# A change to a kernel

A Trainium2 kernel in raw Bass. Each change is traced through the code before it is run; then its result is given, and at the end why.

## The inputs

From the reference program:

~~~python
D_MODEL = 1024
BATCH = 1
SEQ = 512
DEPTH = 1
N_MEM = 256
GDN_HEADS = 8
GDN_DK = 128
GDN_DV = 128
GDN_KW = GDN_HEADS * GDN_DK
GDN_VW = GDN_HEADS * GDN_DV
SHORT_CONV = 4
CHUNK = 64
CONV_CH = D_MODEL
CONV_WIDTH = 31
XATTN_HEADS = 4
XATTN_HD = D_MODEL // XATTN_HEADS
D_FF = 2816
QKV_W = 2 * GDN_KW + GDN_VW
IN_SIZES = (QKV_W, GDN_VW, GDN_HEADS, GDN_HEADS, 2 * CONV_CH, 2 * D_MODEL)
IN_WIDTH = QKV_W + GDN_VW + 2 * GDN_HEADS + 2 * CONV_CH + 2 * D_MODEL
DN_ALPHA = (2 * DEPTH) ** 0.25
DN_BETA = (8 * DEPTH) ** -0.25
LN_EPS = 1e-5
RMS_EPS = 1e-6
_first_inputs = first_inputs
_narrow_inputs = first_inputs
D_MIX = 2 * D_MODEL
SSD_WIDTH = D_MIX // 2
SSD_HEAD_DIM = 64
SSD_HEADS = SSD_WIDTH // SSD_HEAD_DIM
SSD_GROUPS = 2
SSD_HPG = SSD_HEADS // SSD_GROUPS
SSD_STATE = 128
SSD_CONV = 5
SSD_CHUNK = 64
XBC_WIDTH = SSD_WIDTH + 2 * SSD_GROUPS * SSD_STATE
HG_WIDTH = D_MIX - SSD_WIDTH
HG_EXPAND = 128
HG_HEADS = HG_WIDTH // HG_EXPAND
HG_DK = HG_EXPAND
def setup_inputs(seed=0):
    out = dict(first_inputs(seed))
    for name, value in second_inputs(seed + 1).items():
        if name != "x":
            out[name + "_2"] = value
    for name, value in third_inputs(seed + 2).items():
        if name != "x":
            out[name + "_3"] = value
    return out
def setup_inputs(seed=0):
    import zlib
    import numpy as np
    out = dict(_drawn_inputs(seed))
    spreads = {}
    factors = {'d_skip_2': 62.518, 'e_sgu_ln_b_3': 2.696}
    for name, (base, spread) in spreads.items():
        noise = np.random.default_rng([zlib.crc32(name.encode()), seed]).standard_normal(out[name].shape)
        drawn = base * np.exp(spread * noise) if base else spread * noise
        out[name] = __import__('jax').numpy.asarray(drawn.astype(out[name].dtype))
    for name, factor in factors.items():
        out[name] = (out[name] * factor).astype(out[name].dtype)
    return out
~~~

## The kernel

This version passes the check below. Parts that the changes do not touch are left out, as marked.

~~~python
import math
from contextlib import ExitStack
from itertools import zip_longest
import concourse.bass as bass
from concourse import mybir
F32 = mybir.dt.float32
U32 = mybir.dt.uint32
ALU = mybir.AluOpType
ACT = mybir.ActivationFunctionType
AX = mybir.AxisListType.X
MUL, ADD, SUB, MAX, MIN = ALU.mult, ALU.add, ALU.subtract, ALU.max, ALU.min
TOK = 512
NT = 4
D = 1024
# ... lines 15 to 37 left out
        self.dry, self.at, self.count = True, {}, {}
# ... lines 39 to 44 left out
        self.at[step] = (sem, self.count[sem.name])
# ... lines 46 to 52 left out
class Engine:
    def __init__(self, name, eng, at):
        self.name, self.e, self.at, self.seen, self.latest = name, eng, at, {}, (None, 0)
# ... lines 56 to 65 left out
    def wait_ge(self, sem, value):
        if sem is not None and self.seen.get(sem.name, 0) < value:
            self.seen[sem.name] = value
            self.e.wait_ge(sem, value)
    def inc(self, sem, *step):
        self.at.add(sem, 1, step)
        self.latest = self.at.at[step]
        return sem
    def also(self, *step):
        self.at.at[step] = self.latest
# ... lines 76 to 84 left out
        self.i, self.user, self.of, self.order, self.before = {}, {}, {}, [], {}
        self.turn = tuple(range(self.n))
    def take(self, *step, among=None):
        among = tuple(among or self.turn)
        i = self.i.get(among, 0)
        k, self.i[among] = among[i % len(among)], i + 1
        before = self.user.get(k)
        self.user[k], self.of[step], self.before[step] = step, k, before
        self.order.append((step, k, before))
        return k, before
# ... lines 95 to 105 left out
    def __init__(self, name, W, c0, nf, nk, X, ready, tok=False, among=None, seven=None):
        self.among, self.seven = among, seven
        self.name, self.W, self.c0, self.nf, self.nk, self.X, self.ready = name, W, c0, nf, nk, X, ready
# ... lines 109 to 125 left out
def assemble(nc, ctx, io, out):
    at = Marks()
    def sb(name, shape):
        return ctx.enter_context(nc.sbuf_tensor(name, shape, F32))
    sem = {}
# ... lines 131 to 142 left out
    T = [sb(f"tmp{i}", [128, 516])[:, :] for i in range(8)]
    t512 = [t[:, 0:TOK] for t in T]
# ... lines 145 to 147 left out
    PS = [ctx.enter_context(nc.psum_tensor(f"ps{i}", [128, 512], F32))[:, :] for i in range(8)]
    banks, weights, sets = Turns(8), Turns(4), Turns(2)
# ... lines 150 to 158 left out
    def par(name, k=0):
        return params[:, PCOL[name] + k:PCOL[name] + k + 1]
# ... lines 161 to 166 left out
    ident, ones = const("ident"), const("ones")
    def bank(*step):
        return PS[banks.of.get(step, 0)]
# ... lines 170 to 233 left out
        n, (S, first, _, _) = min(8, g.nk - kg) // 2, g.seven
# ... lines 235 to 238 left out
    def pe_seven(pe, g, j, kg=0):
# ... lines 240 to 242 left out
        n, w, S, _ = seven_room(g, j, kg)
# ... lines 244 to 254 left out
        def sums(q):
# ... lines 256 to 269 left out
        pe.wait_ge(*at("sums", *step))
# ... lines 271 to 279 left out
    def act_seven(a, g, j, kg=0):
        step = (g.name, j, kg)
        before = sets.before.get(step)
# ... lines 283 to 286 left out
        a.copy(first, bank("seven", 0, *step)[:, 0:256]).then_inc(
            a.inc(sem["act", "dense"], "out", "seven", 0, *step), 1)
    def dve_seven_weights(v, g, j, kg=0):
        s, step = sem["dve", "dense"], (g.name, j, kg)
        before = sets.before.get(step)
# ... lines 292 to 294 left out
        _, ((a11, a12), (a21, a22)), S, _ = seven_room(g, j, kg)
        v.tt(S[0], a21, a22, ADD).then_inc(v.inc(s, "sum 0", *step), 1)
        v.tt(S[2], a21, a11, SUB).then_inc(v.inc(s, "sum 2", *step), 1)
# ... lines 298 to 300 left out
        v.tt(S[3], a12, S[1], SUB).then_inc(v.inc(s, "sums", *step), 1)
    def dve_halves(v, key, X, XS, m, ready):
# ... lines 303 to 307 left out
        v.tt(a, x[:, 1:2, :].broadcast_to([128, 2, 256]), x[:, 0:4:3, :], SUB).then_inc(
            v.inc(s, "halves 1", *key, m), 1)
        v.wait_ge(*at("halves 1", *key, m))
        v.tt(b[:, 0, :], x[:, 3, :], a[:, 0, :], SUB).then_inc(v.inc(s, "halves 2", *key, m), 1)
        v.wait_ge(*at("halves 2", *key, m))
        v.tt(b[:, 1, :], x[:, 2, :], b[:, 0, :], SUB).then_inc(v.inc(s, "halves", *key, m), 1)
# ... lines 314 to 336 left out
        for (g, j, kg), slot, before in weights.order:
# ... lines 338 to 353 left out
    def pe_sum(pe, name, aps, ready, lhsT=None):
        b, before = banks.take(*name)
        if before:
            pe.wait_ge(*at("out", *before))
        for k, a in enumerate(aps):
            pe.wait_ge(*at(*ready[k]))
            i = pe.mm(PS[b][:, 0:a.shape[1]], ones if lhsT is None else lhsT, a, start=k == 0, stop=k == len(aps) - 1)
        i.then_inc(pe.inc(sem["pe", "norm"], "mm", *name), 1)
    def pe_squares(pe, name, nt):
        b, before = banks.take("squares", name)
        if before:
            pe.wait_ge(*at("out", *before))
        for k in range(nt):
            pe.wait_ge(*at("square", name, k))
            pe.mm(PS[b], ones, t512[1 + k % 3], start=k == 0, stop=k == nt - 1).then_inc(
                pe.inc(sem["pe", "norm"], "mm", "squares", name, k), 1)
    def dve_total(v, name, k, X, ready):
        v.wait_ge(*at(*ready, k))
        if k > 1:
            v.wait_ge(*at("total", name, k - 1))
        if k:
            v.tt(t512[5], t512[5] if k > 1 else X(0), X(k), ADD).then_inc(v.inc(sem["dve", "norm"], "total", name, k), 1)
    def dve_total_squares(v, name, k):
        v.wait_ge(*at("square", name, k))
        if k > 1:
            v.wait_ge(*at("square total", name, k - 1))
# ... lines 380 to 386 stand in the diff
        a.wait_ge(*at(*ready, k))
        if k >= 3:
            a.wait_ge(*(at("square total", name, max(1, k - 3)) if total else at("mm", "squares", name, k - 3)))
        a.act(t512[1 + k % 3], X(k), ACT.Square).then_inc(a.inc(sem["act", "norm"], "square", name, k), 1)
    def act_squares(a, name, X, ready, nt, total=False):
        for k in range(nt):
# ... lines 393 to 419 stand in the diff
            a.wait_ge(*at("scaled", name, k))
# ... lines 421 to 435 stand in the diff
        if bias is not None:
            for k in range(nt):
                a.wait_ge(*at("scaled", name, k))
                a.act(out(k), out(k), ACT.Identity, bias=bias(k), scale=scale(k)).then_inc(
# ... lines 440 to 452 stand in the diff
        for c in range(NT):
            t = pe.mm(PS[b][:, 4 * i + c:4 * i + c + 1], sq[:, c * 128:(c + 1) * 128], ones[:, 0:1], start=True, stop=True)
        t.then_inc(pe.inc(sem["pe", "norm"], "mm", "head sums", name, i), 1)
    def dve_head_root(v, name, n, last, scale, eps):
        v.wait_ge(*at("mm", "head sums", name, last))
        v.ts(HR[:, 0:n], bank("head sums", name)[:, 0:n], scale, eps, MUL, ADD).then_inc(
            v.inc(sem["dve", "norm"], "out", "head sums", name), 1)
    def act_head_root(a, name, n):
        a.wait_ge(*at("out", "head sums", name))
        a.act(HR[:, 0:n], HR[:, 0:n], ACT.Sqrt).then_inc(a.inc(sem["act", "norm"], "head root", name), 1)
    def dve_head_rstd(v, name, n):
        v.wait_ge(*at("head root", name))
        v.recip(HR[:, 0:n], HR[:, 0:n]).then_inc(v.inc(sem["dve", "norm"], "head rstd", name), 1)
    def pe_head_spread(pe, name, i):
        b, before = banks.take("head", name, i)
        if before:
            pe.wait_ge(*at("out", *before))
        pe.wait_ge(*at("head rstd", name))
        for c in range(NT):
            t = pe.mm(PS[b][:, c * 128:(c + 1) * 128], HR[:, 4 * i + c:4 * i + c + 1].broadcast_to([128, 128]), ident,
                      start=True, stop=True)
        t.then_inc(pe.inc(sem["pe", "norm"], "mm", "head", name, i), 1)
    def dve_conv(v, s, step, out, src, taps, w, bias=None):
        v.ts(out, src[:, 0:TOK], w(0), bias if bias is not None else 0.0, MUL, ADD).then_inc(
            v.inc(s, "tap", 0, *step), 1)
        for j in range(1, taps):
            v.wait_ge(*at("tap", j - 1, *step))
            v.stt(out, src[:, j:j + TOK], w(j), out, MUL, ADD).then_inc(v.inc(s, "tap", j, *step), 1)
        v.also(*step)
    def act_softplus(a, s, name, x, tmp):
        a.act(tmp, x, ACT.Abs).then_inc(a.inc(s, "abs", name), 1)
        a.wait_ge(*at("abs", name))
        a.act(tmp, tmp, ACT.Exp, scale=-1.0).then_inc(a.inc(s, "exp", name), 1)
        a.wait_ge(*at("exp", name))
        a.act(tmp, tmp, ACT.Ln, bias=1.0).then_inc(a.inc(s, "log", name), 1)
    X = mem(0, 8)
# ... lines 489 to 500 left out
    FFN = {"ffn1": ffn_gemms("ffn1", 1, ("x0",)), "ffn2": ffn_gemms("ffn2", 2, ("ln", "ln3"))}
    def ffn_steps(name):
        g, u, d = FFN[name]
        both = [(p, j, 0) for j in range(0, 22, 2) for p in (g, u)]
# ... lines 505 to 526 left out
    def dve_ffn(v, name, ready, total, aside=iter(())):
# ... lines 528 to 575 left out
    def dve_seven_residual(v, g, j, room, ready, total):
# ... lines 577 to 581 left out
        v.stt(two_of(X, j), two_of(X, j), ALPHA, mem(room[0], 2).ap, MUL, ADD).then_inc(
# ... lines 583 to 586 left out
    def dve_residual(v, name, ready, total, fs=range(8)):
        for f in fs:
            v.wait_ge(*at(*ready, f))
            v.wait_ge(*at("mm", name, f))
            v.stt(X(f), X(f), ALPHA, bank(name, f), MUL, ADD).then_inc(v.inc(sem["dve", "dense"], "out", name, f), 1)
# ... lines 592 to 640 left out
    def act_inverse(a, s, name, Dm, DT, n=4):
        yield
        a.wait_ge(*at("mm", "inv d", 1, *name))
        a.copy(Dm[:, 0:n * 128], bank("inv d", 1, *name)[:, 0:n * 128]).then_inc(
            a.inc(s, "out", "inv d", 1, *name), 1)
        yield
        for m in LEVELS[1:]:
            if m > 2:
                a.wait_ge(*at("mm", "inv t", m, *name))
                a.copy(DT[:, 0:n * 128], bank("inv t", m, *name)[:, 0:n * 128]).then_inc(
# ... lines 651 to 655 left out
    def start_inverse(v, s, name, MT, DT, fwd, n=4):
        v.tt(c3(DT), c3(MT), mid(const(("a" if fwd else "b") + "1"), n), MUL).then_inc(v.inc(s, "inv first", *name), 1)
        v.wait_ge(*at("inv first", *name))
        v.tt(c3(DT), mid(ident, n), c3(DT), SUB).then_inc(v.inc(s, "inv start", *name), 1)
    def dve_inverse(v, s, name, x, Dm, DT, fwd, n=4):
# ... lines 661 to 664 left out
        for m in LEVELS[1:]:
# ... lines 666 to 678 left out
            if m < 64:
                o = halves(Dm[:, 0:w], m, h)
                v.wait_ge(*at("out", "inv d" if m == 2 else "inv y", m // 2, *name))
                v.tt(o, o, halves(b[:, 0:w], m, h), SUB).then_inc(v.inc(s, "out", "inv y", m, *name), 1)
# ... lines 683 to 721 left out
    mcol = lambda k: md[:, k:k + 1]
# ... lines 723 to 737 left out
        b, before = banks.take("mod")
# ... lines 739 to 757 left out
        b, before = banks.take("head sums", "qk", among=(0,))
# ... lines 759 to 779 left out
        b, before = banks.take("head sums", "o1")
# ... lines 781 to 857 left out
    def dve_mixers(v):
# ... lines 859 to 863 left out
        def conv31(f):
            v.wait_ge(*at("out", "glu lin", f))
            v.wait_ge(*at("cp pad"))
            dve_conv(v, s, ("conv31", f), Yc(f), Cp(f), 31, lambda j: par("conv_dw_w", 8 * j + f),
                     bias=par("conv_dw_b", f))
# ... lines 869 to 884 left out
        def scaled(i):
# ... lines 886 to 979 left out
        b, before = banks.take("gdn e", c)
# ... lines 981 to 1130 left out
    def act_gdn_steps(a, c):
        s = sem["act", "gdn"]
        ts_ = slice(c * 128, (c + 1) * 128)
        for half in range(2):
# ... lines 1135 to 1138 left out
            a.copy(vn_at.ap[:, hs, :], c3(bank("gdn vn", c, half))).then_inc(a.inc(s, "out", "gdn vn", c, half), 1)
            yield
            a.wait_ge(*at("mm", "gdn o", c, half))
            a.copy(O1.ap[:, hs, ts_], c3(bank("gdn o", c, half))).then_inc(a.inc(s, "out", "gdn o", c, half), 1)
# ... lines 1143 to 1195 left out
    def dve_gdn(v):
        def out(f, b):
            v.wait_ge(*at("out", f"gc{f // 2}", f % 2))
            v.wait_ge(*at("mm", "conv out", f))
            v.stt(YC(f), b, par("b_conv_out", f), GC(f), ADD, MUL).then_inc(
# ... lines 1201 to 1219 left out
    def act_xattn_keys(a, fs):
        after(a, "mix")
        for f in fs:
            a.wait_ge(*at("mm", "xk", f))
            a.copy(KT(f), bank("xk", f)[:, 0:256]).then_inc(a.inc(sem["act", "xattn"], "out", "xk", f), 1)
# ... lines 1225 to 1267 left out
    def act_xattn(a):
# ... lines 1269 to 1272 left out
        for t in range(NT):
            mx, ssum = xsm.ap[:, 0, t * 8:t * 8 + 4], xsm.ap[:, 0, t * 8 + 4:t * 8 + 8]
            a.wait_ge(*at("score max", t))
            for h in range(4):
                a.act(E.ap[:, t, h * 256:(h + 1) * 256], bank("scores", t, h // 2)[:, (h % 2) * 256:(h % 2) * 256 + 256],
                      ACT.Exp, bias=mx[:, h:h + 1], scale=XSC, accum_out=ssum[:, h:h + 1]).then_inc(
# ... lines 1279 to 1281 left out
        for j in range(0, 1024, 256):
            for t in range(2):
                a.wait_ge(*at("mm", "xv", t, j))
                a.copy(VM.ap[:, t, j:j + 256], bank("xv", t, j)[:, 0:256]).then_inc(a.inc(s, "out", "xv", t, j), 1)
        for f in range(8):
            a.wait_ge(*at("mm", "probs", f))
            a.copy(PT(f), bank("probs", f)).then_inc(a.inc(s, "out", "probs", f), 1)
        for f in range(8):
            a.wait_ge(*at("mm", "xo in", f))
            a.copy(O2(f), bank("xo in", f)).then_inc(a.inc(s, "out", "xo in", f), 1)
# ... lines 1292 to 1294 left out
    def dve_xattn(v):
# ... lines 1296 to 1299 left out
        for m in range(4):
            dve_halves(v, ("xattn x",), X, ATT, m, ("ln", "ln2"))
        dve_seven_weights(v, *steps[1])
        for n in range(4):
            g, j = steps[n]
            dve_seven_out(v, g, j, 0, 10240 + TOK * j)
            for f in (j, j + 1):
                v.also("out", "xq", f)
            if n < 2:
                dve_seven_weights(v, *steps[n + 2])
        for t in range(NT):
# ... lines 1311 to 1316 left out
            v.ts(mx, mx, -XSC, None, MUL).then_inc(v.inc(s, "score max", t), 1)
# ... lines 1318 to 1327 left out
        for n in range(4, 8):
            dve_seven_residual(v, *steps[n], (34944, used), ("ln", "ln2"), "ln3")
# ... lines 1330 to 1334 left out
    H = mem(4352, 8)
    h2 = ("rms", "b2 in")
# ... lines 1337 to 1342 left out
    MO = mem(33024, 1, 1024)(0)
    G_up = [Gemm(f"up{i}", io["w_up_2"], 2048 * i, 16, 8, H, ("rms", "b2 mlp"), seven=(*MS2, MX, ("mlp x",)))
            for i in range(2)]
    G_down = [Gemm(f"down{i}", io["w_down_2"][2048 * i:2048 * i + 2048, :], 0, 8, 16, U2, ("relu2", i),
                   seven=(*MS2, MH, ("mlp h", i))) for i in range(2)]
    def mlp_steps():
# ... lines 1349 to 1355 stand in the diff
        pe.fence("out2")
        pe_total_squares(pe, "b2 mlp")
        run(pe_pair(pe, G_up[0], 0))
        for step in mlp_steps():
            run(pe_seven(pe, *step))
        pe_total_squares(pe, "b2 final")
# ... lines 1362 to 1368 stand in the diff
        act_rms(a, "b2 mlp", X, ("out", "out2 1"), out=H, bias=lambda k: mcol(24 + k), scale=lambda k: mcol(56 + k),
                total=True)
        for f in range(2):
            a.wait_ge(*at("mm", "up0", f))
            a.act(MO[:, TOK * f:TOK * f + TOK], bank("up0", f), ACT.Relu).then_inc(
                a.inc(sem["act", "dense"], "out", "up0", f), 1)
        for g, j, kg in mlp_steps():
            act_seven(a, g, j, kg)
            if g is G_down[1] and j and kg == 0:
                for f in (j - 2, j - 1):
                    act_square(a, "b2 final", X, ("out", "down1"), f, True)
        for f in (6, 7):
            act_square(a, "b2 final", X, ("out", "down1"), f, True)
# ... lines 1382 to 1387 stand in the diff
        s = sem["dve", "dense"]
        for f in range(8):
            dve_out2(v, 1, f, bank("out2 1", f))
            if f:
                dve_total_squares(v, "b2 mlp", f - 1)
        dve_total_squares(v, "b2 mlp", 7)
        v.fence("out2")
        after(v, "out2")
        dve_rms(v, "b2 mlp", X, ("out", "out2 1"), H)
        steps = mlp_steps()
        for m in range(4):
            dve_halves(v, ("mlp x",), H, MX, m, ("rms", "b2 mlp"))
# ... lines 1400 to 1405 left out
        dve_halves(v, ("mlp h", 0), U2, MH, 0, ("relu2", 0))
        used = ("relu2", 0, 1)
        for n, (g, j, kg) in enumerate(steps):
# ... lines 1409 to 1412 left out
            if g is G_up[i]:
                two = U2.ap[:, j:j + 2, :].rearrange("p a b -> p (a b)")
                v.stt(two, MO, 0.0, MO, MAX, MUL).then_inc(v.inc(s, "relu2", i, j), 1)
                v.also("relu2", i, j + 1)
                used = ("relu2", i, j)
            else:
                for f in (j, j + 1):
                    done = ("out", f"down{i}") if kg else ("part", f"down{i}")
                    v.wait_ge(*at(*(("part", f"down{i}") if kg else ("out", "down0" if i else "out2 1")), f))
                    v.stt(X(f), MO[:, TOK * (f - j):TOK * (f - j) + TOK], mcol(40 + f), X(f), MUL, ADD).then_inc(
                        v.inc(s, *done, f), 1)
                    used = (*done, f)
                    if i and kg and j:
                        dve_total_squares(v, "b2 final", f - 2)
            if n + 2 < len(steps):
                dve_seven_weights(v, *steps[n + 2])
            if g is G_up[i]:
                dve_halves(v, ("mlp h", i), U2, MH, j // 2, ("relu2", i))
        for f in (6, 7):
            dve_total_squares(v, "b2 final", f)
        dve_rms(v, "b2 final", X, ("out", "down1"), X, scale=lambda k: par("final_norm_w_2", k))
# ... lines 1434 to 1457 left out
    def act_hv(a, j):
        for t in range(NT):
            a.wait_ge(*at("mm", "hv", t, j))
            a.copy(HV[j // 512].ap[:, t, j % 512:j % 512 + 256], bank("hv", t, j)[:, 0:256]).then_inc(
                a.inc(sem["act", "ssd"], "out", "hv", t, j), 1)
            yield
    def act_ssd_fill(a):
        def out(f, b):
            a.wait_ge(*at("mm", "hq", f))
            a.copy(HQ(f), b).then_inc(a.inc(sem["act", "ssd"], "out", "hq", f), 1)
# ... lines 1468 to 1559 left out
    def act_ssd(a):
        s = sem["act", "ssd"]
        after(a, "ffn2")
        for f in range(12):
# ... lines 1564 to 1568 left out
            a.copy(src[:, 2:514], bank("xbc", f)).then_inc(a.inc(s, "out", "xbc", f), 1)
            V, k = conv5(f)
            a.wait_ge(*at("conv5", f))
            a.act(V(k), t512[f % 4], ACT.Silu, bias=par("conv_b_2", f)).then_inc(a.inc(s, "xbc", f), 1)
        for t in range(NT):
            a.wait_ge(*at("mm", "dt", t, 0))
            a.copy(s_raw[:, t, :], bank("dt", t, 0)[:, 0:16]).then_inc(a.inc(s, "out", "dt", t, 0), 1)
# ... lines 1576 to 1782 left out
        b, before = banks.take("hg level", i, n)
# ... lines 1784 to 1805 left out
        b, before = banks.take("hg level", i, 6)
# ... lines 1807 to 1816 left out
        for b, before in two:
# ... lines 1818 to 1860 left out
    def act_hg_levels(a, i):
# ... lines 1862 to 1867 left out
        for k in range(2):
            ps, fs = slice(64 * k + 32 * d, 64 * k + 32 * d + 32), slice(32 - 32 * d, 64 - 32 * d)
            a.copy(AD[g].ap[ps, :, fs], b[ps, :, fs]).then_inc(a.inc(s, "out", "hg level", i, 5), 1)
# ... lines 1871 to 1875 left out
        for k in range(2):
            a.copy(AF[g].ap[HALF[k], :, HALF[k]], AD[g].ap[HALF[k], :, :]).then_inc(a.inc(s, "hg a", i, k), 1)
# ... lines 1878 to 1882 left out
        for hd in range(2):
# ... lines 1884 to 1886 left out
            a.copy(KTR[:, 512 * hd:512 * hd + 512], bank("hg kt", i, hd)).then_inc(a.inc(s, "out", "hg kt", i, hd), 1)
        yield
        yield
    def pe_hg_chain(pe, i):
# ... lines 1891 to 1922 left out
        b, before = banks.take("hg sums", i)
        if before:
            pe.wait_ge(*at("out", *before))
        for hd in range(2):
            pe.wait_ge(*at("hg square", h + hd))
# ... lines 1928 to 1930 left out
        t.then_inc(pe.inc(s, "mm", "hg sums", i), 1)
        yield
    def act_hg_chain(a, i):
# ... lines 1934 to 1937 left out
        if d == 0:
            for hd in range(2):
                a.wait_ge(*at("mm", "hg o", i, hd))
                a.copy(Y2(8 + h + hd), bank("hg o", i, hd)).then_inc(a.inc(s, "out", "hg o", i, hd), 1)
            return
        yield
        if i > 4:
            a.wait_ge(*at("mm", "hg sums", i - 1))
        for hd in range(2):
            a.wait_ge(*at("out", "hg o", i, hd))
            a.act(t512[hd], Y2(8 + h + hd), ACT.Square).then_inc(a.inc(s, "hg square", h + hd), 1)
        yield
    def dve_hg_chain(v, i):
# ... lines 1951 to 1978 left out
        v.wait_ge(*at("mm", "hg sums", i))
        v.ts(HGR(i - 4), bank("hg sums", i)[:, 0:8], 1.0 / 128, 1e-6, MUL, ADD).then_inc(v.inc(s, "out", "hg sums", i), 1)
# ... lines 1981 to 1993 left out
    def dve_out2(v, k, f, b):
# ... lines 1995 to 1998 left out
        v.stt(X(f), b, mcol(16 + f), X(f), MUL, ADD).then_inc(v.inc(sem["dve", "dense"], "out", f"out2 {k}", f), 1)
    def pe_hgrn(pe):
# ... lines 2001 to 2003 left out
        for j in range(0, 8, 2):
            run(pe_pair(pe, G_hg, j))
            for h in (j, j + 1):
# ... lines 2007 to 2009 left out
                pe.wait_ge(*at("hg rstd"))
# ... lines 2011 to 2014 left out
                t.then_inc(pe.inc(sem["pe", "hgrn"], "mm", "hg rstd all", h), 1)
    def act_hgrn(a):
# ... lines 2017 to 2021 left out
        a.wait_ge(*at("out", "hg sums", 7))
        a.act(HGR.ap, HGR.ap, ACT.Sqrt).then_inc(a.inc(s, "hg root"), 1)
        for f in range(8):
            a.wait_ge(*at("mm", "hg gate", f))
            if f < 2:
                a.wait_ge(*at("mm", "hg sums", 7))
            a.act(t512[f], bank("hg gate", f), ACT.Silu).then_inc(a.inc(s, "out", "hg gate", f), 1)
    def pool_hgrn(p):
        s = sem["pool", "hgrn"]
        after(p, "ssd")
        for k in range(2):
            if k:
                p.wait_ge(*at("hg masks"))
            for n in range(6):
                for d in range(2):
                    src = ident if n == 5 else const(("a" if d == 0 else "b") + str(1 << n))
                    p.move(HM.ap[HALF[k], n, HALF[d]], src[HALF[k], HALF[k]]).then_inc(p.inc(s, "hg masks"), 1)
# ... lines 2039 to 2045 left out
    def dve_hgrn(v):
# ... lines 2047 to 2049 left out
        v.tt(HB[:, 0:16], raw, raw, SUB).then_inc(v.inc(s, "hg bounds", 0), 1)
# ... lines 2051 to 2055 left out
        v.tt(HB[:, 0:16], HB[:, 0:16], HB[:, 0:16], SUB).then_inc(v.inc(s, "hg bounds", 4), 1)
        v.wait_ge(*at("hg bounds", 4))
        v.ts(HB[:, 16:32], HB[:, 0:16], 1e-30, None, MAX).then_inc(v.inc(s, "hg bounds", 5), 1)
        v.ts(HB[:, 32:48], HB[:, 0:16], -1.0, 1.0, MUL, ADD).then_inc(v.inc(s, "hg bounds"), 1)
        hg_rounds(v, dve_hg_prepare, dve_hg_levels, dve_hg_chain, dve_hg_fill)
        v.wait_ge(*at("hg root"))
        v.recip(HGR.ap, HGR.ap).then_inc(v.inc(s, "hg rstd"), 1)
        for h in range(8):
            v.wait_ge(*at("mm", "hg rstd all", h))
            v.stt(Y2(8 + h), Y2(8 + h), par("hg_norm_w_2"), bank("hg rstd all", h), MUL, MUL).then_inc(
                v.inc(s, "out", "hg rstd all", h), 1)
            v.wait_ge(*at("out", "hg rstd all", h))
# ... lines 2068 to 2070 left out
    H3 = mem(4096, 8)
# ... lines 2072 to 2074 left out
    x3 = ("rms", "b2 final")
# ... lines 2076 to 2079 left out
    G_even = {n: Gemm("even " + n, e_in, k * D, 8, 8, H3, ("rms", "even"), seven=(*ES, EX, ("even x",)))
              for n, k in (("x", 0), ("b", 1), ("c", 2), ("z", 3), ("u", 4), ("v", 5), ("s", 6))}
    G_eout = Gemm("even out", io["e_w_out_3"], 0, 8, 16, Y3, ("y3",), seven=(*ES, EY, ("even y",)))
    def even_steps():
        e = [(G_even["v"], j, 0) for j in (2, 4, 6)]
        e += [(G_even[n], j, 0) for j in range(0, 8, 2) for n in "xcbz"][1:]
        e += [(G_even[n], j, 0) for n in "us" for j in range(0, 8, 2)]
        return e + [(G_eout, j, kg) for j, kg in ((0, 0), (2, 0), (0, 8), (2, 8), (4, 0), (4, 8), (6, 0), (6, 8))]
# ... lines 2088 to 2094 stand in the diff
            run(pe_seven(pe, *step))
        pe_ln(pe, "sgu", between=lambda pe: run(pe_pair(pe, G_even["x"], 0)))
        for step in steps[3:18]:
            run(pe_seven(pe, *step))
        for f in range(8):
            b, before = banks.take("sgu tp", f)
            if before:
                pe.wait_ge(*at("out", *before))
            pe.wait_ge(*at("ln", "sgu", f))
            for c in range(NT):
                t = pe.tp(PS[b][:, c * 128:(c + 1) * 128], V3.ap[:, f, c * 128:(c + 1) * 128], ident)
# ... lines 2106 to 2109 left out
            pe.wait_ge(*at("sgu weights"))
            pe.wait_ge(*at("out", "sgu tp", f))
            for c in range(NT):
                t = pe.mm(PS[b][:, c * 128:(c + 1) * 128], t512[f][:, c * 128:(c + 1) * 128], GW(f), start=True, stop=True)
            t.then_inc(pe.inc(s, "mm", "sgu", f), 1)
        for step in steps[18:]:
# ... lines 2116 to 2122 stand in the diff
        steps = even_steps()
        for step in steps[0:3]:
            act_seven(a, *step)
        act_ln(a, "sgu", V3, "e_sgu_ln_g_3", "e_sgu_ln_b_3")
        a.wait_ge(*at("pad3", 0))
        for f in range(2):
            a.wait_ge(*at("mm", "even x", f))
            a.copy(pad3[0].ap[:, f, 1:513], bank("even x", f)).then_inc(a.inc(s, "out", "even x", f), 1)
# ... lines 2131 to 2137 left out
        for f in range(8):
            a.wait_ge(*at("mm", "sgu tp", f))
            a.copy(t512[f], bank("sgu tp", f)).then_inc(a.inc(s, "out", "sgu tp", f), 1)
# ... lines 2141 to 2144 left out
        act_out = {3: (0, 1), 4: (2, 3), 6: (4, 5)}
        for n, step in enumerate(steps[26:]):
            act_seven(a, *step)
            for f in act_out.get(n, ()):
                act_square(a, "odd", X, x4, f, True)
        for f in (6, 7):
# ... lines 2151 to 2156 stand in the diff
            dve_halves(v, ("even x",), H3, EX, m, ("rms", "even"))
        def weights_of(n):
            if n < len(steps):
                dve_seven_weights(v, *steps[n])
        def took(g, j):
            for f in (j, j + 1):
                v.also("out", g.name, f)
        weights_of(0)
        weights_of(1)
        for f in range(2):
            dve_total(v, "sgu", f, V3, ("out", "even v"))
        for n in range(3):
# ... lines 2169 to 2171 left out
            for f in (j, j + 1):
                dve_total(v, "sgu", f, V3, ("out", "even v"))
            weights_of(n + 2)
        dve_ln(v, "sgu", V3, ("out", "even v"), 1e-5)
# ... lines 2176 to 2179 left out
        for n, (g, j, _) in enumerate(steps[3:18], 3):
# ... lines 2181 to 2187 left out
            if g is G_even["c"]:
# ... lines 2189 to 2191 left out
                for f in (j, j + 1):
                    v.wait_ge(*at("out", "even x", f))
                v.wait_ge(*at("out", "seven", 3, g.name, j, 0))
                v.tt(src.ap[:, :, 1:513], src.ap[:, :, 1:513], EO, MUL).then_inc(v.inc(s, "even xc", j), 1)
                v.wait_ge(*at("even xc", j))
                for f in (j, j + 1):
                    dve_conv(v, s, ("conv3", f), Y3(f), src(f % 2), 3, lambda i: par("e_conv_w_3", 8 * i + f))
            if g is G_even["b"]:
# ... lines 2200 to 2202 left out
                v.tt(y, y, EO, MUL).then_inc(v.inc(s, "even bxc", j), 1)
                used = ("even bxc", j)
            if g is G_even["z"]:
# ... lines 2206 to 2208 left out
                v.wait_ge(*at("even bxc", j))
                v.wait_ge(*at("out", "even z", j))
# ... lines 2211 to 2213 left out
        v.wait_ge(*at("sgu bias"))
# ... lines 2215 to 2217 left out
        for n, (g, j, _) in enumerate(steps[18:26], 18):
            y = Y3.ap[:, 8 + j:10 + j, :]
            if g is G_even["u"]:
# ... lines 2221 to 2224 left out
                v.tt(y, y, EO, MUL).then_inc(v.inc(s, "out", "even u", j), 1)
# ... lines 2226 to 2228 left out
            else:
                v.wait_ge(*at("y3", 6 + j))
                dve_seven_out(v, g, j, 0, 20480)
                v.wait_ge(*at("out", "even s", j))
                v.wait_ge(*at("out", "even u", j))
# ... lines 2234 to 2240 left out
        for n, (g, j, kg) in enumerate(steps[26:], 26):
# ... lines 2242 to 2245 left out
            for f in (j, j + 1):
                v.wait_ge(*at(*(("part", g.name, f) if kg else (*x3, f))))
# ... lines 2248 to 2256 left out
    x4 = ("out", "even out")
# ... lines 2258 to 2270 left out
    def pe_odd(pe):
        s = sem["pe", "odd"]
# ... lines 2273 to 2319 left out
        dft_d(3)
        run(pe_pair(pe, G_oc, 2))
        dft_s(3)
        run(pe_pair(pe, G_oc, 4))
        fnet(3)
        run(pe_pair(pe, G_oc, 6))
        run(pe_gemm(pe, G_of))
# ... lines 2327 to 2333 stand in the diff
        p(0)
        p(1)
        for j in range(2, 24, 2):
            act_seven(a, G_p, j)
        p(24)
        a.fence("p")
        act_rwkv(a)
# ... lines 2341 to 2349 left out
        def dft_d(g):
            for c in range(NT):
# ... lines 2352 to 2354 left out
                a.copy(U4(c), bank("dft d", g, c)[:, 0:256]).then_inc(a.inc(s, "out", "dft d", g, c), 1)
        def dft_s(g):
            a.wait_ge(*at("y4", g))
            a.wait_ge(*at("mm", "dft s", g))
            a.copy(t512[g], bank("dft s", g)).then_inc(a.inc(s, "out", "dft s", g), 1)
        def fnet(g):
            a.wait_ge(*at("mm", "fnet", g))
            a.copy(YF(g), bank("fnet", g)).then_inc(a.inc(s, "out", "fnet", g), 1)
# ... lines 2363 to 2372 left out
        fnet(1)
        dft_s(2)
        fnet(2)
        dft_d(3)
        dft_s(3)
        fnet(3)
# ... lines 2379 to 2385 stand in the diff
            dve_halves(v, ("odd x",), H3, G_p.seven[2], m, ("rms", "odd"))
        for j in (2, 4):
            dve_seven_weights(v, G_p, j)
        for j in range(2, 24, 2):
            dve_seven_out(v, G_p, j, 0, 8193 + 514 * j, 514)
            for f in (j, j + 1):
                v.also("out", "p", f)
# ... lines 2393 to 2406 left out
        for f in range(8):
            if f == 4:
                yf(3)
            v.wait_ge(*at(*x4, f))
            v.wait_ge(*at("mm", "odd out", f))
            v.tt(X(f), X(f), bank("odd out", f), ADD).then_inc(v.inc(s, "out", "odd out", f), 1)
        for f in range(8):
            v.wait_ge(*at("out", "odd out", f))
            v.wait_ge(*at("mm", "odd out f", f))
            v.tt(X(f), X(f), bank("odd out f", f), ADD).then_inc(v.inc(s, "out", "odd out f", f), 1)
            if f:
                dve_total_squares(v, "final", f - 1)
        dve_total_squares(v, "final", 7)
        dve_rms(v, "final", X, ("out", "odd out f"), X, scale=lambda k: par("final_norm_g_3", k))
# ... lines 2421 to 2450 left out
        b, before = banks.take(*name)
# ... lines 2452 to 2458 left out
        b, before = banks.take(*name)
# ... lines 2460 to 2467 left out
    def act_shifted(a, s, step, out, f, d):
        a.wait_ge(*at("out", "p", f))
        a.wait_ge(*at("rw mix"))
        a.act(out, PP.ap[:, f, 1:513], ACT.Copy, scale=om(25 * d + f)).then_inc(a.inc(s, "mixed half", *step), 1)
    def dve_shifted(v, s, step, out, f, d):
        o = 0 if d == 0 else 2
        v.wait_ge(*at("mixed half", *step))
        v.stt(out, PP.ap[:, f, o:o + 512], par("o_mu_3", 25 * d + f), out, MUL, ADD).then_inc(v.inc(s, *step), 1)
# ... lines 2476 to 2489 left out
        for b, before in two:
# ... lines 2491 to 2551 left out
    def act_rw_products(a, i):
# ... lines 2553 to 2559 left out
        a.act(t_sg, bank("rw w", i), ACT.Sigmoid, bias=par("o_w0_3", 8 * d + ft)).then_inc(
            a.inc(s, "out", "rw w", i), 1)
        a.wait_ge(*at("mm", "rw a", i))
        a.act(t_al, bank("rw a", i), ACT.Sigmoid, bias=par("o_a0_3", 8 * d + ft)).then_inc(
# ... lines 2564 to 2570 left out
        a.act(u3(s1), mdl if d == 0 else u3(s3), ACT.Exp, scale=-C0).then_inc(a.inc(s, "rw s1", i), 1)
        a.act(u3(s2), u3(s3) if d == 0 else mdl, ACT.Exp, scale=-C0).then_inc(a.inc(s, "rw s2", i), 1)
        a.wait_ge(*at("rw s2", i))
        a.act(u3(s3), tot, ACT.Exp, scale=-C0).then_inc(a.inc(s, "rw s3", i), 1)
        yield
        a.wait_ge(*at("rw pc", i))
        a.act(t_ep, t_pc, ACT.Exp, scale=-C0).then_inc(a.inc(s, "rw ep", i), 1)
        a.act(t_en, t_pc, ACT.Exp, scale=C0).then_inc(a.inc(s, "rw en", i), 1)
# ... lines 2579 to 2584 left out
        a.act(t_kk, t_k, ACT.Square, scale=par("o_k_k_3", ft)).then_inc(a.inc(s, "rw kk square", i), 1)
# ... lines 2586 to 2601 left out
        for k in range(3):
            a.wait_ge(*at("mm", "rw tp", i, k))
            a.copy(VK(k), bank("rw tp", i, k)).then_inc(a.inc(s, "out", "rw tp", i, k), 1)
# ... lines 2605 to 2608 left out
        a.copy(RPs[i % 3], bank("rw rhs own", i)).then_inc(a.inc(s, "out", "rw rhs own", i), 1)
        yield
        if d == 0:
# ... lines 2612 to 2614 left out
            a.copy(Y4(ft), bank("rw y own", i)).then_inc(a.inc(s, "out", "rw y own", i), 1)
        yield
    def dve_rw_products(v, i):
# ... lines 2618 to 2644 left out
        v.ts(r_st[0], bank("rw kk", i)[:, 0:8], 1.0, 1e-12, MUL, MAX).then_inc(v.inc(s, "out", "rw kk", i), 1)
        v.wait_ge(*at("rw kk root", i))
        v.recip(r_st[0], r_st[0]).then_inc(v.inc(s, "rw kk rstd", i), 1)
# ... lines 2648 to 2654 left out
        v.wait_ge(*at("mm", "rw kk all", i))
        v.stt(FM(0), t_k, par("o_k_k_3", ft), bank("rw kk all", i), MUL, MUL).then_inc(
# ... lines 2657 to 2661 left out
        v.ts(t_al, t_al, par("o_k_a_3", ft), om(50 + ft), MUL, ADD).then_inc(v.inc(s, "rw al", i), 1)
# ... lines 2663 to 2676 left out
        v.stt(t_k, t_k, par("o_r_k_3", ft), t_r, MUL, MUL).then_inc(v.inc(s, "rw kr", i), 1)
# ... lines 2678 to 2788 left out
    def act_rw_chain(a, i):
# ... lines 2790 to 2797 left out
        a.wait_ge(*at("out", "rw mean", ft))
        a.act(r_sq, Y4(ft), ACT.Square).then_inc(a.inc(s, "rw centred square", ft), 1)
# ... lines 2800 to 2802 left out
    def dve_rw_chain(v, i):
# ... lines 2804 to 2808 left out
        for n, c in enumerate(ssd_order(d)):
# ... lines 2810 to 2816 left out
            v.ts(RS(1), bank("rw u", i, n)[:, 0:128], -1.0, None, MUL).then_inc(v.inc(s, "out", "rw u", i, n), 1)
            if 0 < n < NT - 1:
                v.ts(RS_S, RS_S, s3[:, c:c + 1], None, MUL).then_inc(v.inc(s, "rw s old", i, n), 1)
            yield
            if n < NT - 1:
# ... lines 2822 to 2829 left out
                v.also("out", "rw ds", i, n)
                ahead = ssd_order(d)[n + 1]
                v.wait_ge(*at("rw s", i, n))
                v.stt(RS_S1((n + 1) % 2), RS_S, s1[:, ahead:ahead + 1], block, MUL, MUL).then_inc(
# ... lines 2834 to 2844 left out
        v.wait_ge(*at("mm", "rw mean", ft))
        v.stt(y, bank("rw mean", ft), -1.0 / 64, y, MUL, ADD).then_inc(v.inc(s, "out", "rw mean", ft), 1)
        yield
        v.wait_ge(*at("mm", "rw var", ft))
        v.ts(r_st[1], bank("rw var", ft)[:, 0:8], 1.0 / 64, 64e-5, MUL, ADD).then_inc(v.inc(s, "out", "rw var", ft), 1)
        v.wait_ge(*at("rw root", ft))
        v.recip(r_st[1], r_st[1]).then_inc(v.inc(s, "rw rstd", ft), 1)
        yield
        v.wait_ge(*at("mm", "rw rstd all", ft))
        v.stt(y, y, par("o_lnx_g_3", ft), bank("rw rstd all", ft), MUL, MUL).then_inc(
            v.inc(s, "out", "rw rstd all", ft), 1)
        v.wait_ge(*at("out", "rw rstd all", ft))
        v.wait_ge(*at("rw bonus", ft))
        v.stt(y, y, par("o_lnx_b_3", ft), bon, ADD, ADD).then_inc(v.inc(s, "rw out", ft), 1)
# ... lines 2859 to 2868 left out
    def act_rw_aside(a, r):
        if r == 14:
            return
        def out(f, b):
            a.wait_ge(*at("mm", "f", f))
            a.copy(F4(f), b).then_inc(a.inc(sem["act", "odd"], "out", "f", f), 1)
        yield from out_gemm(G_f, out)
        def gate(f, b):
            a.wait_ge(*at("mm", "zc", f))
            a.act(t512[f], b, ACT.Silu).then_inc(a.inc(sem["act", "odd"], "out", "zc", f), 1)
        for j in (0, 2):
# ... lines 2880 to 2885 stand in the diff
                v.stt(H3b(k), X(k), par("o_norm_g_3", k), t512[7], MUL, MUL).then_inc(
                    v.inc(sem["dve", "norm"], "rms", "odd 2", k), 1)
                yield
    def pe_rwkv(pe):
        input_here("lora")
        banks.only(range(1, 8))
# ... lines 2892 to 2903 left out
    def dve_rwkv(v):
# ... lines 2905 to 2907 left out
        v.ts(OM[:, 0:50], mu, -1.0, 1.0, MUL, ADD).then_inc(v.inc(s, "rw mix mu"), 1)
        v.ts(OM[:, 50:58], params[:, PCOL["o_k_a_3"]:PCOL["o_k_a_3"] + 8], -1.0, 1.0, MUL, ADD).then_inc(
# ... lines 2910 to 2914 left out
    def sp_input(sp, name):
# ... lines 2916 to 2930 left out
        if name == "sgu":
            after(sp, "b2")
            sp.e.dma_start(GB.ap.rearrange("p a b -> p (a b)"),
                           io["sgub"].partition_broadcast(128).rearrange("p a n -> p (a n)")).then_inc(
                at.add(inputs["sgub"], 16, ("sgu bias",)), 16)
# ... lines 2936 to 2951 left out
    def sync_program(eng):
# ... lines 2953 to 2961 left out
        for k in range(8):
            sp.wait_ge(*at("rms", "final", k))
# ... lines 2964 to 3080 left out
~~~

## The check

Each version is built for the chip and then run in the instruction-level simulator with its race detector on. The run must end, and the outputs must be finite and agree with the reference within bounds. A version can fail by a data race, a semaphore race, a deadlock, NaN or inf, wrong values, a read of memory that it has not written, or a refusal by the build. The simulator fills memory that was never written with NaN and refuses most reads of bytes that still belong to an earlier tile.

## Change 1, to the kernel above

~~~diff
--- before.py
+++ after.py
@@ -380,7 +380,27 @@
         if k:
             v.tt(t512[6], t512[6] if k > 1 else t512[1], t512[1 + k % 3], ADD).then_inc(
                 v.inc(sem["dve", "norm"], "square total", name, k), 1)
+    NR = T[4][:, 512:516]
+    COLUMNS = ("ln1", "ln3", "ln4", "b2 in", "b2 mlp", "b2 final", "even", "odd", "final")
+    def pe_columns(pe, name):
+        b, before = banks.take("squares", name)
+        if before:
+            pe.wait_ge(*at("out", *before))
+        pe.wait_ge(*at("square total", name, 7))
+        for c in range(NT):
+            t = pe.mm(PS[b][:, c:c + 1], t512[6][:, c * 128:(c + 1) * 128], ones[:, 0:1], start=True, stop=True)
+        t.then_inc(pe.inc(sem["pe", "norm"], "mm", "squares", name, 7), 1)
+        b, before = banks.take("rstd all", name)
+        if before:
+            pe.wait_ge(*at("out", *before))
+        pe.wait_ge(*at("rstd", name))
+        for c in range(NT):
+            t = pe.mm(PS[b][:, c * 128:(c + 1) * 128], NR[:, c:c + 1].broadcast_to([128, 128]), ident, start=True,
+                      stop=True)
+        t.then_inc(pe.inc(sem["pe", "norm"], "mm", "rstd all", name), 1)
     def pe_total_squares(pe, name):
+        if name in COLUMNS:
+            return pe_columns(pe, name)
         pe_sum(pe, ("squares", name), [t512[6]], [("square total", name, 7)])
         pe.also("mm", "squares", name, 7)
     def act_square(a, name, X, ready, k, total):
@@ -393,27 +413,36 @@
             act_square(a, name, X, ready, k, total)
     def act_root(a, name, out):
         a.wait_ge(*at("out", "squares", name))
+        if name in COLUMNS:
+            out = NR
         a.act(out, out, ACT.Sqrt).then_inc(a.inc(sem["act", "norm"], "root", name), 1)
     def dve_rstd(v, name, out, scale, eps, nt):
-        s = sem["dve", "norm"]
+        s, sums = sem["dve", "norm"], bank("squares", name)
+        if name in COLUMNS:
+            out, sums = NR, sums[:, 0:NT]
         v.wait_ge(*at("mm", "squares", name, nt - 1))
-        v.ts(out, bank("squares", name), scale, eps, MUL, ADD).then_inc(v.inc(s, "out", "squares", name), 1)
+        v.ts(out, sums, scale, eps, MUL, ADD).then_inc(v.inc(s, "out", "squares", name), 1)
         v.wait_ge(*at("root", name))
         v.recip(out, out).then_inc(v.inc(s, "rstd", name), 1)
+        if name in COLUMNS:
+            v.wait_ge(*at("mm", "rstd all", name))
+            return bank("rstd all", name)
         v.wait_ge(*at("rstd", name))
+        return out
     def pe_ln(pe, name, X=None, ready=None, between=lambda pe: None):
         if X is None:
             pe_sum(pe, ("mean", name), [t512[5]], [("total", name, 7)])
         else:
             pe_sum(pe, ("mean", name), [X(k) for k in range(8)], [(*ready, k) for k in range(8)])
         between(pe)
-        pe_squares(pe, name, 8)
+        if name in COLUMNS:
+            pe_columns(pe, name)
+        else:
+            pe_squares(pe, name, 8)
     def act_ln(a, name, X, g, bias, func=ACT.Identity, between=lambda a: None, later=lambda a: None):
         s = sem["act", "norm"]
-        a.wait_ge(*at("mm", "mean", name))
-        a.act(t512[0], bank("mean", name), ACT.Copy, scale=1.0 / D).then_inc(a.inc(s, "out", "mean", name), 1)
         between(a)
-        act_squares(a, name, X, ("centred", name), 8)
+        act_squares(a, name, X, ("centred", name), 8, name in COLUMNS)
         later(a)
         act_root(a, name, t512[4])
         for k in range(8):
@@ -421,15 +450,23 @@
             a.act(X(k), X(k), func, bias=par(bias, k), scale=par(g, k)).then_inc(a.inc(s, "ln", name, k), 1)
     def dve_ln(v, name, X, ready, eps, between=lambda v: None):
         s = sem["dve", "norm"]
-        v.wait_ge(*at("out", "mean", name))
+        v.wait_ge(*at("mm", "mean", name))
         for k in range(8):
             v.wait_ge(*at(*ready, k))
-            v.tt(X(k), X(k), t512[0], SUB).then_inc(v.inc(s, "centred", name, k), 1)
+            v.stt(X(k), bank("mean", name), -1.0 / D, X(k), MUL, ADD).then_inc(v.inc(s, "centred", name, k), 1)
+            if k == 7:
+                v.also("out", "mean", name)
+            if name in COLUMNS and k > 2:
+                dve_total_squares(v, name, k - 2)
         between(v)
-        dve_rstd(v, name, t512[4], 1.0 / D, eps, 8)
+        if name in COLUMNS:
+            for k in (6, 7):
+                dve_total_squares(v, name, k)
+        rstd = dve_rstd(v, name, t512[4], 1.0 / D, eps, 8)
         for k in range(8):
             v.wait_ge(*at("centred", name, k))
-            v.tt(X(k), X(k), t512[4], MUL).then_inc(v.inc(s, "scaled", name, k), 1)
+            v.tt(X(k), X(k), rstd, MUL).then_inc(v.inc(s, "scaled", name, k), 1)
+        v.also("out", "rstd all", name)
     def act_rms(a, name, X, ready, nt=8, out=None, bias=None, scale=None, total=False, rstd=t512[4]):
         act_squares(a, name, X, ready, nt, total)
         act_root(a, name, rstd)
@@ -440,13 +477,16 @@
                     a.inc(sem["act", "norm"], "rms", name, k), 1)
     def dve_rms(v, name, X, ready, out, scale=None, eps=1e-6, nt=8, rstd=t512[4]):
         s = sem["dve", "norm"]
-        dve_rstd(v, name, rstd, 1.0 / (128 * nt), eps, nt)
+        rstd = dve_rstd(v, name, rstd, 1.0 / (128 * nt), eps, nt)
         for k in range(nt):
             v.wait_ge(*at(*ready, k))
             if scale is None:
                 v.tt(out(k), X(k), rstd, MUL).then_inc(v.inc(s, "scaled", name, k), 1)
             else:
                 v.stt(out(k), X(k), scale(k), rstd, MUL, MUL).then_inc(v.inc(s, "rms", name, k), 1)
+        if name == "odd":
+            v.move(t512[7], rstd).then_inc(v.inc(s, "odd rstd kept"), 1)
+        v.also("out", "rstd all", name)
     HR = small
     def pe_head_sums(pe, name, b, i, sq, ready):
         pe.wait_ge(*at(*ready))
@@ -1349,7 +1389,7 @@
         return [p for i in range(2) for p in [(G_up[i], j, 0) for j in range(2 - 2 * i, 16, 2)] +
                 [(G_down[i], j, kg) for j in range(0, 8, 2) for kg in (0, 8)]]
     def pe_block2(pe):
-        pe_squares(pe, "b2 in", 8)
+        pe_columns(pe, "b2 in")
         pe_ssd(pe)
         pe_hgrn(pe)
         run(pe_gemm(pe, G_out2[1]))
@@ -1362,7 +1402,7 @@
     def act_block2(a):
         for o in (48, 56):
             a.wait_ge(*at("mod scale", o))
-        act_rms(a, "b2 in", X, ("ln", "ln4"), out=H, bias=mcol, scale=lambda k: mcol(48 + k))
+        act_rms(a, "b2 in", X, ("ln", "ln4"), out=H, bias=mcol, scale=lambda k: mcol(48 + k), total=True)
         act_ssd(a)
         act_hgrn(a)
         a.fence("out2")
@@ -1382,6 +1422,8 @@
         act_root(a, "b2 final", t512[4])
     def dve_block2(v):
         after(v, "ffn2")
+        for k in range(8):
+            dve_total_squares(v, "b2 in", k)
         dve_rms(v, "b2 in", X, ("ln", "ln4"), H)
         dve_ssd(v)
         dve_hgrn(v)
@@ -2088,7 +2130,7 @@
     def pe_even(pe):
         s = sem["pe", "even"]
         input_here("sgu")
-        pe_squares(pe, "even", 8)
+        pe_columns(pe, "even")
         steps = even_steps()
         run(pe_pair(pe, G_even["v"], 0))
         for step in steps[0:3]:
@@ -2116,7 +2158,7 @@
             run(pe_seven(pe, *step))
     def act_even(a):
         s = sem["act", "even"]
-        act_rms(a, "even", X, x3)
+        act_rms(a, "even", X, x3, total=True)
         for f in range(2):
             a.wait_ge(*at("mm", "even v", f))
             a.copy(V3(f), bank("even v", f)).then_inc(a.inc(s, "out", "even v", f), 1)
@@ -2151,6 +2193,8 @@
             act_square(a, "odd", X, x4, f, True)
     def dve_even(v):
         s = sem["dve", "even"]
+        for k in range(8):
+            dve_total_squares(v, "even", k)
         dve_rms(v, "even", X, x3, H3, scale=lambda k: par("e_norm_g_3", k))
         steps = even_steps()
         for m in range(4):
@@ -2327,7 +2371,7 @@
         pe_total_squares(pe, "final")
     def act_odd(a):
         s = sem["act", "odd"]
-        act_root(a, "odd", t512[7])
+        act_root(a, "odd", None)
         def p(f):
             a.wait_ge(*at("mm", "p", f))
             a.copy(PP.ap[:, f, 1:513], bank("p", f)).then_inc(a.inc(s, "out", "p", f), 1)
@@ -2379,7 +2423,7 @@
         act_rms(a, "final", X, ("out", "odd out f"), total=True)
     def dve_odd(v):
         s = sem["dve", "odd"]
-        dve_rms(v, "odd", X, x4, H3, scale=lambda k: par("o_norm_g_3", k), rstd=t512[7])
+        dve_rms(v, "odd", X, x4, H3, scale=lambda k: par("o_norm_g_3", k))
         v.fill(PP.ap[:, :, 0:1], 0.0).then_inc(v.inc(s, "pp left"), 1)
         v.fill(PP.ap[:, :, 513:514], 0.0).then_inc(v.inc(s, "pp pad"), 1)
         for m in range(4):
@@ -2880,6 +2924,7 @@
             yield from out_pair(G_zc, j, gate)
     def dve_rw_aside(v, r):
         if r == 14:
+            v.wait_ge(*at("odd rstd kept"))
             v.wait_ge(*at("mm", "rw a", 15))
             v.wait_ge(*at("mm", "rw u", 13, NT - 1))
             for k in range(8):
~~~

### Trace

1. The hunks, in order.
 - H1: adds `NR = T[4][:, 512:516]`, the list `COLUMNS`, `pe_columns` (banks "squares" and "rstd all") and a redirect in `pe_total_squares`.
 - H2: `act_root` and `dve_rstd` use `NR`, and `dve_rstd` returns a tile or a bank. `pe_ln` and `act_ln` switch to totals, and the ScalarE copy of the mean into `t512[0]` is removed.
 - H3: `dve_ln` centres from the PSUM mean, interleaves totals in `t512[6]`, and marks "out mean" and "out rstd all".
 - H4: `dve_rms` takes the returned operand, and "odd" keeps a copy in `t512[7]`.
 - H5, H6, H7: "b2 in" goes to columns and totals.
 - H8, H9, H10: the same for "even".
 - H11, H12: "odd" drops `rstd=t512[7]`.
 - H13: `dve_rw_aside` waits for "odd rstd kept".

2. Arithmetic of `pe_columns`. `t512[6][:, c*128:(c+1)*128]` is the stationary operand and `ones[:, 0:1]` the moving one. Output partition m, column c holds the sum over 128 partitions of token c*128+m. For c=0 this covers tokens 0-127, and for c=3 tokens 384-511. `dve_rstd` reads `sums[:, 0:NT]`, four columns, into `NR`, which is 516-512=4 columns wide. The spread computes sum_k NR[k,c]*ident[k,n] = NR[n,c] on every partition, so column c*128+n holds token c*128+n. The scale is 1/1024 in both `dve_ln` and `dve_rms` with nt=8. The values match the old all-ones product.

3. Four matmuls with `start=True` go to one bank. Does the later start destroy earlier columns? The Trainium skill's PSUM page says the first-matmul flag clears written-bits over the bank, not data, and then overwrites its own elements. Columns 0..3 are disjoint and never accumulated again, and the 4x128 spread is the same case. The bits of the addressed columns are set by each write. This closes.

4. Who writes `NR` before its first read? DVE `v.ts(out, sums, ...)` marks "out squares"; ScalarE waits for that and does Sqrt in place; DVE waits "root" and runs `v.recip(out, out)`; PE waits `at("rstd", name)`. DVE then waits "mm rstd all" before going on, so the next norm's `v.ts` into `NR` follows PE's read. The removed same-engine wait on "rstd" is not missed, since DVE now reads the bank.

5. Can other code own columns 512:516 of T[4]? `act_ssd` writes `src[:, 2:514]`, which suggests a tile with pads at 0:2 and 514:516. The lines choosing `src` and filling its pads are left out. `NR` is finished before the "b2 in" scaling, and the old `t512[4]` stayed live until after that scaling over columns 0:2. A filler ordered after the old reads is ordered after `NR` too. A right-pad filler ordered separately cannot be excluded from the printed lines. No norm in `COLUMNS` runs between "b2 in" and "b2 mlp", so `NR` does not overwrite pads during the SSD work.

6. Totals in `dve_ln`: k=3 calls total 1, k=5 total 3, k=7 total 5, then 6 and 7 follow. `act_square` k=3 writes `t512[1]` and waits total 1, which read `t512[1]` and `t512[2]`. k=4 writes `t512[2]` and waits max(1,1)=1. k=5 writes `t512[3]` and waits total 2, which read `t512[1+2%3]`=`t512[3]`. k=7 writes `t512[2]` and waits total 4, which read `t512[1+4%3]`=`t512[2]`. Slots are safe.
 Is there a cycle? Total 1 needs square 1, which needs centred 1, issued before centred 3. Total 5, issued after centred 7, needs square 5, which needs total 2. None turns back.

7. Is the first write of `t512[6]` (k=1) ordered after PE's last read of it? In a previous columns norm DVE waited "mm squares" for that read. For "even" the previous such norm is "b2 final"; for "b2 in" it is "ln4". Their first square writes follow an `act_root` that waited "out squares", and that follows total 7. For `t512[1..3]` this closes the ScalarE side as well. For ln1 and ln3 any other earlier users of T[6] lie in omitted lines.

8. Blocking of PE. Before, `pe_ln` left PE free after the squares; now PE stops on "rstd". Does ScalarE need later PE work before its root? In "b2 in", "even", "b2 mlp" and "final", `act_rms` runs squares and root together. In "b2 final", `act_root` follows square 7. In "odd", `act_root` is the first line after the fill of squares. DVE reaches `dve_rms` directly after its totals in each. For `act_ln`, `later(a)` stands between squares and root, and `between(a)` before the squares; a callback waiting on later PE or DVE work would close a cycle. The call sites of ln1, ln3 and ln4 are left out. The visible "sgu" call has PE work between, and it is not in `COLUMNS`, nor is ln2.

9. The removed mean copy. `dve_ln` now waits "mm mean" and computes bank * (-1/D) + X, the same centred value. It takes one PSUM tensor input plus one SBUF input, legal for VectorE. "out mean" is marked by `v.also` at k==7 immediately after centred 7, before any total changes `latest`, so the bank is released after its last reader. `t512[5]` is rewritten by DVE only after it waited PE's mean. `t512[0]` loses both its writer and its only reader in this path, and H3 leaves no `t512[0]`.

10. The "rstd all" bank. `v.tt(X(k), X(k), rstd, MUL)` and `v.stt(out(k), X(k), scale(k), rstd, ...)` each have one PSUM input. The release is `v.also("out", "rstd all", name)` after k=7, so it covers all eight reads. For names outside `COLUMNS` it makes an unused mark. In sgu PE may work in another bank meanwhile, while the mean bank stays held until "out mean". No other engine touches either bank while held.

11. "odd". `v.move(t512[7], rstd)` reads the bank before the release, since `latest` is the move's mark. `dve_rw_aside` reads `t512[7]` as an SBUF operand after "odd rstd kept". Could the move overwrite something live? The sgu matmul reads `t512[7]` for f=7 earlier; the old `v.ts` wrote `t512[7]` even earlier than the move, in the same norm. Could a new user come between? `dve_odd` issues the move inside its first call, before the pad fills. `act_root(a, "odd", None)` is safe because `out = NR` replaces None.

12. "b2 in" and "even" totals. ScalarE squares with total=True wait totals 1.. from k=3; `dve_block2` and `dve_even` issue totals 0..7 before `dve_rms`. For k=0 the call only waits. PE waits "square total 7", which exists. The two `pe_squares` calls are replaced, and with total=True no wait on "mm squares name k-3" remains there.

13. Weighing. The printed lines give consistent values, legal operands, and complete marks. The riskiest new access is PE's read of `NR` as a broadcast stationary operand, closed by `pe.wait_ge(*at("rstd", name))` and, for its reuse, by `v.wait_ge(*at("mm", "rstd all", name))`. The remaining exposure is omitted callbacks of the `ln` calls (deadlock) and omitted users of T[4]'s tail or T[6] (race). The forecast is a pass.

Verdict before the run: it passes the check (chance of passing: 80 in 100).

### Result

The version passed the check. It also gave the right result on a Trainium2 chip.

## Why change 1 passed

A near version failed with a data race:

~~~text
PsumBankConflict: PSUM bank conflict (core 0): Activation READ(ps6) and the earlier DVE READ(ps6) both use PSUM bank 6, partitions 0-31, and nothing orders them: the earlier instruction is DVE instruction #3123 and engine Activation is only synchronized with DVE instructions through #3116.
[cut]
~~~

From that version to this one:

~~~diff
--- before.py
+++ after.py
@@ -484,7 +484,7 @@
                 v.tt(out(k), X(k), rstd, MUL).then_inc(v.inc(s, "scaled", name, k), 1)
             else:
-                if name == "odd" and k == nt - 1:
-                    v.wait_ge(*at("odd rstd kept"))
                 v.stt(out(k), X(k), scale(k), rstd, MUL, MUL).then_inc(v.inc(s, "rms", name, k), 1)
+        if name == "odd":
+            v.move(t512[7], rstd).then_inc(v.inc(s, "odd rstd kept"), 1)
         v.also("out", "rstd all", name)
     HR = small
@@ -2373,6 +2373,4 @@
         s = sem["act", "odd"]
         act_root(a, "odd", None)
-        a.wait_ge(*at("mm", "rstd all", "odd"))
-        a.copy(t512[7], bank("rstd all", "odd")).then_inc(a.inc(s, "odd rstd kept"), 1)
         def p(f):
             a.wait_ge(*at("mm", "p", f))
@@ -2927,4 +2925,5 @@
     def dve_rw_aside(v, r):
         if r == 14:
+            v.wait_ge(*at("odd rstd kept"))
             v.wait_ge(*at("mm", "rw a", 15))
             v.wait_ge(*at("mm", "rw u", 13, NT - 1))
~~~

The place most easily broken is the "odd" norm. Its rstd row now stays in the PSUM bank "rstd all", yet `dve_rw_aside` still needs it later in `t512[7]`.

In the near version ScalarE made that copy: `a.copy(t512[7], bank("rstd all", "odd"))` after `a.wait_ge(*at("mm", "rstd all", "odd"))`. DVE passes the same matmul and reads the bank in its `v.stt` calls. Only k == nt - 1 waited for "odd rstd kept", so the reads k=0 to 6 were unordered against the copy. The message reports two reads, Activation and DVE #3123, on ps6, with order known only through #3116. Likely #3116 is the `v.recip` and the seven next DVE instructions are k=0 to 6. The pair is not named by source line.

The message and the Trainium skill's PSUM page agree: two engines in one bank and quadrant conflict, reads included.

Here `v.move(t512[7], rstd)` puts the copy on DVE, behind the eight `v.stt`. DVE becomes the bank's only reader. The following `v.also("out", "rstd all", name)` takes the move's mark, so the release covers the copy. `v.wait_ge(*at("odd rstd kept"))` orders the later read of `t512[7]` after its write.

The trace in hindsight. The forecast was right. Steps 10 and 11 decided it: no second engine reads the bank, and the move precedes the release. The last step named PE's read of `NR` as riskiest, while the near run points to the shared "rstd all" bank.

Step 8 is false: "DVE reaches `dve_rms` directly after its totals in each". For "b2 mlp", `v.fence("out2")` and `after(v, "out2")` stand between.

Steps 5, 7 and 8 left doubts on omitted lines: users of T[4]'s tail, earlier users of T[6], and the `ln` callbacks. The simulator pass settles that no such race or deadlock was found in this build; the separate chip run gave the right result.

To carry over. When a value that several instructions read is left in PSUM instead of SBUF, check that every reader of that bank, a side copy included, is on one engine or ordered by a wait, and that the bank's release covers the last of them.
